# A change to a kernel

A Trainium2 kernel in Tile for eight cores. Each change is traced through the code before it is run; then its result is given, and at the end why.

## The inputs

From the reference program:

~~~python
D_MODEL = 1024
BATCH = 1
SEQ = 256
DEPTH = 2
CHUNK = 64
Q_BLOCK = 128
HEAD_DIM = 64
A_Q_HEADS = D_MODEL // (2 * HEAD_DIM)
A_KV_HEADS = A_Q_HEADS // 4
WINDOW = 128
WINDOW_CHUNKS = WINDOW // CHUNK
B_HEADS = D_MODEL // (2 * HEAD_DIM)
C_HEADS = D_MODEL // HEAD_DIM
MEM_LEN = 256
MEM_HEADS = 4
MEM_HEAD_DIM = D_MODEL // MEM_HEADS
D_FF = 256 * ((8 * D_MODEL // 3 + 255) // 256)
N_EXPERTS = 8
TOP_K = 2
D_EXPERT = 7 * D_MODEL // 2
N_EVEN = (DEPTH + 1) // 2
N_ODD = DEPTH // 2
ALPHA = (2.0 * DEPTH) ** 0.25
BETA = (8.0 * DEPTH) ** -0.25
LN_EPS = 1e-5
FORGET_BIAS_INIT = 3.0
AB_SPLITS = (A_Q_HEADS * HEAD_DIM, A_KV_HEADS * HEAD_DIM, A_KV_HEADS * HEAD_DIM,
             B_HEADS * HEAD_DIM, B_HEADS * HEAD_DIM, B_HEADS * HEAD_DIM)
AB_IN = sum(AB_SPLITS)
AB_OUT = (A_Q_HEADS + B_HEADS) * HEAD_DIM
C_SPLITS = (C_HEADS * HEAD_DIM, C_HEADS * HEAD_DIM, C_HEADS * HEAD_DIM, C_HEADS)
C_IN = sum(C_SPLITS)
C_OUT = C_HEADS * HEAD_DIM
def setup_float32(seed: int = 0) -> dict:
    key = jax.random.key(0)
    ks = jax.random.split(key, 20)
    def nrm(k, shape, scale):
        return jax.random.normal(k, shape, jnp.float32) * scale
    d_inv = D_MODEL ** -0.5
    return {
        "x": nrm(ks[0], (BATCH, SEQ, D_MODEL), 1.0),
        "mem": nrm(ks[1], (BATCH, MEM_LEN, D_MODEL), 1.0),
        "ln_g": 1.0 + nrm(ks[2], (DEPTH, 3, D_MODEL), 0.02),
        "ln_b": nrm(ks[3], (DEPTH, 3, D_MODEL), 0.02),
        "mem_wq": nrm(ks[4], (DEPTH, D_MODEL, D_MODEL), d_inv),
        "mem_wkv": nrm(ks[5], (DEPTH, D_MODEL, 2 * D_MODEL), d_inv),
        "mem_wo": nrm(ks[6], (DEPTH, D_MODEL, D_MODEL), d_inv * BETA),
        "ab_w_in": nrm(ks[7], (N_EVEN, D_MODEL, AB_IN), d_inv),
        "ab_sinks": nrm(ks[8], (N_EVEN, A_Q_HEADS), 1.0),
        "ab_w_out": nrm(ks[9], (N_EVEN, AB_OUT, D_MODEL), AB_OUT ** -0.5 * BETA),
        "c_w_in": nrm(ks[10], (N_ODD, D_MODEL, C_IN), d_inv),
        "c_b_f": FORGET_BIAS_INIT + nrm(ks[11], (N_ODD, C_HEADS), 0.1),
        "c_w_out": nrm(ks[12], (N_ODD, C_OUT, D_MODEL), C_OUT ** -0.5 * BETA),
        "ffn_w_gate": nrm(ks[13], (N_EVEN, D_MODEL, D_FF), d_inv),
        "ffn_w_up": nrm(ks[14], (N_EVEN, D_MODEL, D_FF), d_inv),
        "ffn_w_down": nrm(ks[15], (N_EVEN, D_FF, D_MODEL), D_FF ** -0.5 * BETA),
        "moe_router": nrm(ks[16], (N_ODD, D_MODEL, N_EXPERTS), d_inv),
        "moe_w_gate": nrm(ks[17], (N_ODD, N_EXPERTS, D_MODEL, D_EXPERT), d_inv),
        "moe_w_up": nrm(ks[18], (N_ODD, N_EXPERTS, D_MODEL, D_EXPERT), d_inv),
        "moe_w_down": nrm(ks[19], (N_ODD, N_EXPERTS, D_EXPERT, D_MODEL), D_EXPERT ** -0.5 * BETA),
    }
def setup_float32(seed=0):
    import zlib
    import numpy as np
    out = dict(_drawn_inputs(seed))
    spreads = {}
    factors = {'ab_sinks': 7.991, 'c_b_f': 44.04}
    for name, (base, spread) in spreads.items():
        noise = np.random.default_rng([zlib.crc32(name.encode()), seed]).standard_normal(out[name].shape)
        drawn = base * np.exp(spread * noise) if base else spread * noise
        out[name] = __import__('jax').numpy.asarray(drawn.astype(out[name].dtype))
    for name, factor in factors.items():
        out[name] = (out[name] * factor).astype(out[name].dtype)
    return out
def setup_inputs():
    return {k: jnp.asarray(v).astype(jnp.bfloat16) for k, v in setup_float32(0).items()}
~~~

## The kernel

This version passes the check below.

~~~python
from contextlib import ExitStack
import numpy as np
import concourse.bass as bass
from concourse import mybir
ALL8 = ("core_a", "core_b", "hbm")
G8 = [list(range(8))]
BF = mybir.dt.bfloat16
F32 = mybir.dt.float32
I32 = mybir.dt.int32
U32 = mybir.dt.uint32
ACT = mybir.ActivationFunctionType
ALU = mybir.AluOpType
AX = mybir.AxisListType
ALPHA = 4.0 ** 0.25
EPS = 1e-5
NEG = -1.0e30
def input_shard_spec():
    return {
        "mem_wo": (None, None, ALL8),
        "ab_w_out": (None, None, ALL8),
        "ffn_w_gate": (None, None, ALL8),
        "ffn_w_up": (None, None, ALL8),
        "ffn_w_down": (None, ALL8, None),
        "moe_w_gate": (None, ALL8, None, None),
        "moe_w_up": (None, ALL8, None, None),
        "moe_w_down": (None, ALL8, None, None),
    }
def _np_bf16(a):
    import ml_dtypes
    return np.ascontiguousarray(a.astype(ml_dtypes.bfloat16))
def _const_tables():
    i = np.arange(128)
    smask = np.where(i[:, None] >= i[None, :], NEG, 0.0)
    cmask = np.where(i[None, :] > i[:, None], NEG, 0.0)
    ntri = np.where(i[:, None] >= i[None, :], -1.0, 0.0)
    zero = np.zeros((128, 128))
    rtri = np.where(i[:, None] < i[None, :], 1.0, 0.0)
    iota = np.broadcast_to(np.arange(128.0)[None, :], (128, 128))
    cst = np.concatenate([smask, zero, smask, cmask, zero, cmask, ntri, rtri, iota], axis=1)
    bias = np.full((8, 128, 384), NEG)
    for h in range(8):
        slope = 2.0 ** (-(h + 1.0))
        for q in range(256):
            c, qi = divmod(q, 64)
            for kc in (c - 1, c):
                if kc < 0:
                    continue
                k = np.arange(kc * 64, kc * 64 + 64)
                kj = k - (c - 1) * 64
                v = -slope * np.abs(qi + 64 - kj)
                off = 0 if q < 128 else 128
                bias[h, q % 128, off + k] = v
    return _np_bf16(cst), _np_bf16(bias)
O_SM, O_CM, O_NT, O_RT, O_IO = 0, 384, 768, 896, 1024
N_CST = 1152
NSEM = 23
def kernel(tc, ins, outs):
    nc = tc.nc
    out = outs[0]
    cst_np, bias_np = _const_tables()
    cst_d = nc.inline_tensor(cst_np, name="k_cst")
    id_d = nc.inline_tensor(_np_bf16(np.eye(128)), name="k_id")
    bias_d = nc.inline_tensor(bias_np, name="k_bias")
    e8_d = nc.inline_tensor(np.broadcast_to(np.arange(8, dtype=np.float32)[None, :], (32, 8)).copy(), name="k_e8")
    pid_s = nc.sync.partition_id()
    pid_v = nc.vector.partition_id()
    pid_t = nc.tensor.partition_id()
    SLOTS = 128
    V, S, P, T = nc.vector, nc.scalar, nc.gpsimd, nc.tensor
    def bc(ap, shape):
        return ap.to_broadcast(shape)
    es = ExitStack()
    cp = es.enter_context(tc.sbuf_pool(name="cp", bufs=1))
    wk = es.enter_context(tc.sbuf_pool(name="wk", bufs=1))
    pp = es.enter_context(tc.psum_pool(name="pp", bufs=8))
    def bank(dt=F32, name="pb"):
        return pp.tile([128, 512 if dt == F32 else 1024], dt, name=name, tag="bank")
    EXPLN, SILU = "natural_log_exp_and_others", "silu_and_others"
    ET = mybir.EngineType
    es.enter_context(tc.manual_schedule(engines={ET.PE, ET.Activation, ET.DVE, ET.SP}))
    nc.scalar.preload_act_table_set(EXPLN)
    ident_t = cp.tile([128, 128], BF, name="ident")
    ident = ident_t[:]
    cst = cp.tile([128, N_CST], BF, name="cst")
    abias = cp.tile([128, 384], BF, name="abias")
    ones = cp.tile([128, 128], BF, name="ones")
    nones = cp.tile([128, 128], BF, name="nones")
    lnones = cp.tile([128, 128], BF, name="lnones")
    zeros = cp.tile([128, 512], BF, name="zeros")
    of32 = cp.tile([33, 1], F32, name="of32")
    gb = cp.tile([128, 96], F32, name="gb")
    X = [cp.tile([128, 2048], BF, name="xb%d" % i) for i in range(4)]
    M = [cp.tile([128, 8, 32], BF, name="mx%d" % i) for i in range(2)]
    cmbg = cp.tile([128, 2, 8], BF, name="cmbg")
    pd = cp.tile([128, 2, 8, 4, 32], BF, name="pd")
    def v_o(x):
        return x[:].rearrange("p (r f) -> p r f", r=8)
    def v_rs(x, hf):
        return x[:, hf * 1024:hf * 1024 + 1024].rearrange("p (r c t) -> p r c t", r=8, c=4)
    def v_row(x):
        return x[:].rearrange("p (a d) -> p a d", a=2)
    ar = es.enter_context(tc.sbuf_pool(name="ar", bufs=1))
    def at(kb, shape, name):
        return ar.tile(shape, BF, name=name, offset=int(kb * 1024))
    xrow = [at(2 * i, [128, 1024], "xrow%d" % i) for i in range(2)]
    xT = at(4, [128, 8, 256], "xT")
    win = [at(8 + 2 * i, [128, 8, 128], "win%d" % i) for i in range(3)]
    mrow = [at(24 + 2 * i, [128, 1024], "mrow%d" % i) for i in range(2)]
    mT = at(36, [128, 8, 256], "mT")
    wkv = [(at(14, [128, 8, 256], "wk0"), at(18, [128, 8, 256], "wv0")), (at(40, [128, 8, 256], "wk1"), at(44, [128, 8, 256], "wv1"))]
    wq = [at(28, [128, 8, 256], "wq0"), at(96, [128, 8, 256], "wq1")]
    wo = [at(32, [128, 4, 2, 128], "wo0"), at(100, [128, 4, 2, 128], "wo1")]
    KT = [at(144 + i, [128, 2, 256], "KT%d" % i) for i in range(2)]
    VM = [at(146 + i, [128, 2, 256], "VM%d" % i) for i in range(2)]
    wout = [at(48, [128, 8, 128], "wout0"), at(102, [128, 8, 1024], "wout1")]
    fg = at(72, [128, 8, 352], "fg")
    fu = at(77.5, [128, 8, 352], "fu")
    fd = at(83, [128, 3, 1024], "fd")
    cw = [at(89 + 2 * i, [128, 8, 128], "cw%d" % i) for i in range(3)]
    cwf = at(95, [128, 8, 64], "cwf")
    ld = nc.sync.dma_start
    ld(out=ident_t[:], in_=id_d[:, :])
    for i in range(2):
        ld(out=xrow[i][:], in_=ins["x"][0, i * 128:(i + 1) * 128])
    W = ins["ab_w_in"][0].rearrange("(k p) n -> p k n", p=128)
    for i, (b, sh) in enumerate(((0, 1), (768, 1), (512, 4), (1280, 1), (640, 4), (1792, 1))):
        if i == 4:
            ld(out=cst[:], in_=cst_d[:, :])
            ld(out=abias[:], in_=bias_d[bass.ds(pid_s, 1), :, :].rearrange("a p f -> p (a f)"))
        col = (pid_s // 4) * 64 + b if sh == 4 else pid_s * 64 + b
        ld(out=win[i // 2][:, :, (i % 2) * 64:(i % 2) * 64 + 64], in_=W[:, :, bass.ds(col, 64)])
    sk = cp.tile([128, 1], BF, name="sk")
    ld(out=sk[:], in_=ins["ab_sinks"][0:1, bass.ds(pid_s, 1)].to_broadcast([128, 1]))
    lnr = cp.tile([96, 128], BF, name="lnr")
    ld(out=lnr[0:48, :], in_=ins["ln_g"].rearrange("i l (c p) -> (i l c) p", p=128))
    ld(out=lnr[48:96, :], in_=ins["ln_b"].rearrange("i l (c p) -> (i l c) p", p=128))
    hq = pid_s // 2
    bulk = []
    def add(out_, in_, us=0.8):
        bulk.append((us, lambda: ld(out=out_, in_=in_)))
    def add_k(t, src, n, us):
        st = t.shape[1] // n
        for q in range(n):
            add(t[:, q * st:(q + 1) * st], src[:, q * st:(q + 1) * st], us)
    def add_kv(l):
        kv = ins["mem_wkv"][l].rearrange("(k p) n -> p k n", p=128)
        add_k(wkv[l][0], kv[:, :, bass.ds(hq * 256, 256)], 2, 0.8)
        add_k(wkv[l][1], kv[:, :, bass.ds(hq * 256 + 1024, 256)], 2, 0.8)
    def add_qo(l):
        add_k(wq[l], ins["mem_wq"][l].rearrange("(k p) n -> p k n", p=128)[:, :, bass.ds(hq * 256, 256)], 2, 0.8)
        add(wo[l][:], ins["mem_wo"][l].rearrange("(h p j) n -> p h j n", h=4, j=2))
    for i in range(2):
        add(mrow[i][:], ins["mem"][0, i * 128:(i + 1) * 128])
    add_kv(0)
    W0 = ins["ab_w_out"][0]
    add(wout[0][0:64], W0[0:512].rearrange("(r p) n -> p r n", p=64))
    add(wout[0][64:128], W0[512:1024].rearrange("(r p) n -> p r n", p=64))
    n_w0 = sum(b[0] for b in bulk)
    add_qo(0)
    for t, w in ((fg, "ffn_w_gate"), (fu, "ffn_w_up")):
        add_k(t, ins[w][0].rearrange("(k p) n -> p k n", p=128), 4, 0.55)
    Wd = ins["ffn_w_down"][0]
    add_k(fd[:, 0:2], Wd[0:256].rearrange("(k p) n -> p k n", p=128), 2, 0.8)
    add(fd[0:96, 2], Wd[256:352], 0.6)
    add_kv(1)
    NB = 7
    wgb, wub, wdb = [], [], []
    place = [120, 48, 0, 24, 72, 96, 120]
    def add_block(b):
        f0, o = b * 512, place[b]
        wg_ = at(o, [128, 8, 512], "wg%d" % b)
        wu_ = at(o + 8, [128, 8, 512], "wu%d" % b)
        wd_ = at(o + 16, [128, 4, 1024], "wd%d" % b)
        wgb.append(wg_)
        wub.append(wu_)
        wdb.append(wd_)
        for t, w in ((wg_, "moe_w_gate"), (wu_, "moe_w_up")):
            src = ins[w][0, 0].rearrange("(k p) f -> p k f", p=128)
            add_k(t, src[:, :, f0:f0 + 512], 4, 0.8)
        src = ins["moe_w_down"][0, 0, f0:f0 + 512].rearrange("(k p) n -> p k n", p=128)
        add_k(wd_, src, 4, 0.8)
    cwf2 = cp.tile([128, 8, 2], BF, name="cwf2")
    bfr = cp.tile([33, 1], BF, name="bfr")
    rtb = cp.tile([128, 8, 8], BF, name="rtb")
    e8 = cp.tile([32, 8], F32, name="e8")
    def add_l1():
        W = ins["c_w_in"][0].rearrange("(k p) n -> p k n", p=128)
        add(cwf2[:], W[:, :, bass.ds(pid_s * 2 + 3072, 2)], 0.45)
        for i in range(3):
            add_k(cw[i], W[:, :, bass.ds(pid_s * 128 + 1024 * i, 128)], 2, 0.73)
        add(bfr[0:1, :], ins["c_b_f"][0:1, bass.ds(pid_s * 2, 1)], 0.1)
        add(bfr[32:33, :], ins["c_b_f"][0:1, bass.ds(pid_s * 2 + 1, 1)], 0.1)
        src = ins["c_w_out"][0].rearrange("(r p) n -> p r n", p=128)
        add_k(wout[1], src, 8, 0.8)
        add_qo(1)
        add(rtb[:], ins["moe_router"][0].rearrange("(k p) e -> p k e", p=128), 0.45)
        add(e8[:], e8_d[:, :], 0.1)
    add_block(0)
    add_l1()
    for b in range(1, NB):
        add_block(b)
    def pump(us, gate=None):
        while bulk and us > 0.3:
            t, f = bulk.pop(0)
            us -= t
            d = f()
            if gate is not None:
                tc.add_manual_dep(d.ins, gate.ins.name, mybir.DependencyInfo(mybir.DependencyClass.Sync, mybir.DependencyReason.DATA), reason="pace")
    V.memset(zeros[:], 0.0)
    V.memset(ones[:], 1.0)
    V.memset(nones[:], -1.0)
    V.memset(lnones[:], 1.0 / 1024.0)
    V.memset(of32[:], 1.0)
    V.memset(bfr[:], 0.0)
    P.memset(cwf[:], 0.0)
    skf = cp.tile([128, 1], F32, name="skf")
    pump(n_w0)
    xall = [t[:] for t in X] + [t[:] for t in M] + [cmbg[:]]
    coll = tc.collective(replica_groups=G8, sems=NSEM, shared_outs=xall)
    cc = coll.__enter__()
    sems = list(cc.sems)
    def exch(dst, src, **pat):
        s = sems.pop(0)
        inc = cc.remote_dma_broadcast_einops(dst, src, remote_sem=s, **pat)
        cc.wait_inc(s, inc, acquire=[dst])
    def a2a(dst, src):
        exch(dst[:], src[:], rearrange="R p S t -> S p R t")
    def gather_h(x, hb):
        for hf in range(2):
            exch(v_rs(x, hf), hb[:, hf * 4:hf * 4 + 4], repeat="R p c t -> S p R c t")
    def h_of(x):
        return lambda k: v_rs(x, k // 4)[:, :, k % 4, :]
    def gather_o(x, o):
        exch(v_o(x), o[:], repeat="R p f -> S p R f")
    def redscat(x, hf):
        exch(v_rs(x, hf), pd[:, hf], rearrange="R p S c t -> S p R c t")
    def warm(n):
        if n:
            pw = bank(name="pwarm")
            for _ in range(n):
                T.matmul(pw[:], zeros[:, 0:128], zeros[:], start=True, stop=True)
    def transposes(src_of, dst_of, rows, name):
        pa_, pb_ = bank(BF, name + "a"), bank(BF, name + "b")
        for k in range(8):
            b_, i_ = (pa_, k) if k < 5 else (pb_, k - 5)
            T.transpose(b_[0:rows, i_ * 128:(i_ + 1) * 128], src_of(k), ident)
        g = V.tensor_copy(dst_of(0, 5), pa_[0:rows, 0:640].rearrange("p (k t) -> p k t", k=5))
        S.copy(dst_of(5, 8), pb_[0:rows, 0:384].rearrange("p (k t) -> p k t", k=3))
        return g
    W_A2A, W_AG, W_LN1, W_LN2 = 3, 6, 3, 9
    warm(5)
    for j in range(2):
        transposes(lambda k: xrow[j][:, k * 128:(k + 1) * 128], lambda a, b: xT[:, a:b, j * 128:(j + 1) * 128], 128, "pxT")
    def g_of(i, l):
        o = (i * 3 + l) * 8
        return gb[:, o:o + 8]
    def b_of(i, l):
        o = 48 + (i * 3 + l) * 8
        return gb[:, o:o + 8]
    def layer_norm(hres, mix, i, l, want_f32=True, fill_pe=None, table=None, send=None, after_sq=None, wl=(0, 0)):
        sh = [128, 8, 32]
        g, b = g_of(i, l), b_of(i, l)
        r = wk.tile(sh, F32, name="ln_r", tag="k1", bufs=6)
        V.scalar_tensor_tensor(r[:], hres[:], ALPHA, mix, ALU.mult, ALU.add)
        rr = wk.tile(sh, BF, name="ln_rr", tag="k1", bufs=6)
        V.tensor_copy(rr[:], r[:])
        rq = wk.tile(sh, BF, name="ln_rq", tag="k1", bufs=6)
        S.square(rq[:], r[:])
        if after_sq:
            after_sq()
        warm(wl[0])
        pm, pq_ = bank(name="pmean"), bank(name="psq")
        for t_, x_ in ((pm, rr), (pq_, rq)):
            for c in range(8):
                T.matmul(t_[:, 0:32], lnones[:], x_[:, c, :], start=(c == 0), stop=(c == 7))
        fp_ = fill_pe[0]() if fill_pe else None
        warm(wl[1])
        mq = wk.tile([128, 32], F32, name="ln_mq")
        V.tensor_copy(mq[:], pm[:, 0:32])
        m2 = wk.tile([128, 32], F32, name="ln_m2")
        S.square(m2[:], mq[:])
        y = wk.tile(sh, F32, name="ln_y", tag="k1", bufs=6)
        V.tensor_sub(y[:], r[:], bc(mq[:].unsqueeze(1), sh))
        var = wk.tile([128, 32], F32, name="ln_var")
        V.tensor_sub(var[:], pq_[:, 0:32], m2[:])
        V.tensor_scalar(var[:], var[:], 0.0, EPS, ALU.max, ALU.add)
        S.activation(var[:], var[:], ACT.Ln)
        rstd = wk.tile([128, 32], F32, name="ln_rstd")
        S.activation(rstd[:], var[:], ACT.Exp, scale=-0.5)
        V.tensor_mul(y[:], y[:], bc(g.unsqueeze(2), sh))
        V.tensor_mul(y[:], y[:], bc(rstd[:].unsqueeze(1), sh))
        hb = wk.tile(sh, BF, name="hb", tag="k1", bufs=6)
        gate = V.tensor_add(hb[:], y[:], bc(b.unsqueeze(2), sh))
        if table:
            nc.scalar.preload_act_table_set(table)
        if send:
            send(hb, gate)
        h = None
        if want_f32:
            h = wk.tile(sh, F32, name="hres", bufs=2)
            V.tensor_add(h[:], y[:], bc(b.unsqueeze(2), sh))
        if fill_pe:
            fill_pe[1](fp_)
        return h, hb, gate
    def col_proj(w_of, rhs_of, mx, npump, filler=None):
        ps = bank(name="pproj")
        for r in range(8):
            T.matmul(ps[:, 0:256], w_of(r), rhs_of(r), start=(r == 0), stop=(r == 7))
        mo = wk.tile([128, 8, 32], BF, name="mo", tag="h", bufs=8)
        g = V.tensor_copy(mo[:].rearrange("p s t -> p (s t)"), ps[:, 0:256])
        a2a(mx, mo)
        pump(npump, g)
        if filler is not None:
            filler()
        return mx[:]
    def mem_t():
        for i in range(2):
            transposes(lambda k: mrow[i][:, k * 128:(k + 1) * 128], lambda a, b: mT[:, a:b, i * 128:(i + 1) * 128], 128, "pmT")
    def mem_k(l):
        ps = bank(name="pmk")
        for jc in range(2):
            for k in range(8):
                T.matmul(ps[:, jc * 256:jc * 256 + 256], wkv[l][0][:, k, jc * 128:jc * 128 + 128], mT[:, k, :], start=(k == 0), stop=(k == 7))
        return ps
    def mem_k_out(l, ps):
        S.mul(KT[l][:].rearrange("p j m -> p (j m)"), ps[:], 1.0 / 16.0)
    def mem_v(l):
        ps = bank(name="pmv")
        for mi in range(2):
            for k in range(8):
                T.matmul(ps[:, mi * 256:mi * 256 + 256], mT[:, k, mi * 128:mi * 128 + 128], wkv[l][1][:, k, :], start=(k == 0), stop=(k == 7))
        return ps
    def mem_v_out(l, ps):
        V.tensor_copy(VM[l][:].rearrange("p j m -> p (j m)"), ps[:])
    pgu = []
    s4 = (pid_t % 2) * 4
    def mem_attn(l, xh, xo, mx, np2, np3):
        hv = h_of(xh)
        pq = bank(name="pmq")
        for jc in range(2):
            for k in range(8):
                T.matmul(pq[:, jc * 128:jc * 128 + 128], wq[l][:, k, jc * 128:jc * 128 + 128], hv(k)[:, bass.ds(s4, 4), :], start=(k == 0), stop=(k == 7))
        qm = wk.tile([128, 256], BF, name="ma_q", tag="h", bufs=8)
        V.tensor_copy(qm[:], pq[:, 0:256])
        warm(1)
        ps = bank(name="pms")
        for jc in range(2):
            T.matmul(ps[:, 0:256], qm[:, jc * 128:jc * 128 + 128], KT[l][:, jc, :], start=(jc == 0), stop=(jc == 1))
        nm = wk.tile([128, 1], F32, name="ma_nm")
        V.tensor_reduce(nm[:], ps[:, 0:256], AX.X, ALU.max, negate=True)
        p = wk.tile([128, 256], BF, name="ma_p", tag="h", bufs=8)
        sm = wk.tile([128, 1], F32, name="ma_s")
        S.activation(p[:], ps[:, 0:256], ACT.Exp, bias=nm[:, 0:1], accum_out=sm[:])
        V.reciprocal(sm[:], sm[:])
        V.tensor_scalar_mul(p[:], p[:], sm[:, 0:1])
        warm(5)
        pt = bank(BF, "pmaT")
        for i in range(2):
            T.transpose(pt[:, i * 128:(i + 1) * 128], p[:, i * 128:(i + 1) * 128], ident)
        pT = wk.tile([128, 256], BF, name="ma_pT", tag="h", bufs=8)
        V.tensor_copy(pT[:], pt[:, 0:256])
        po = bank(name="pmo")
        for jc in range(2):
            for mi in range(2):
                T.matmul(po[:, jc * 128:jc * 128 + 128], VM[l][:, mi, jc::2], pT[:, mi * 128:mi * 128 + 128], start=(mi == 0), stop=(mi == 1))
        om = wk.tile([128, 256], BF, name="ma_o", tag="h", bufs=8)
        g = V.tensor_copy(om[:], po[:, 0:256])
        gather_o(xo, om)
        pump(np2, g)
        warm(9)
        if l == 1:
            for i in range(2):
                pgu.append((bank(name="pmg%d" % i), bank(name="pmu%d" % i)))
                for t_ in pgu[i]:
                    V.memset(t_[:], 0.0)
        ov = xo[:].rearrange("p (r j t) -> p r j t", r=8, j=2)
        return col_proj(lambda r: wo[l][:, r // 2, r % 2, :], lambda r: ov[:, (r // 2) * 2:(r // 2) * 2 + 2, r % 2, :], mx, np3)
    def rs_half(x, hf, ps=None):
        if ps is None:
            ps = bank(name="prs")
        for r in range(8):
            T.matmul(ps[:, hf * 128:hf * 128 + 128], ident, v_rs(x, hf)[:, r], start=(r == 0), stop=(r == 7))
        return ps
    def rs_view(ps):
        return ps[:, 0:256].rearrange("p (c t) -> p c t", c=8)
    warm(3)
    qT = wk.tile([128, 256], BF, name="qT", tag="h", bufs=8)
    kT = wk.tile([128, 256], BF, name="kT", tag="h", bufs=8)
    for half in range(2):
        if half:
            warm(2)
        pq = bank(name="pqk")
        for k in range(8):
            T.matmul(pq[:, 0:256], win[half][:, k, :], xT[:, k, :], start=(k == 0), stop=(k == 7))
        if half:
            V.tensor_copy(kT[:], pq[:, 0:256])
        else:
            S.mul(qT[:], pq[:, 0:256], 0.125)
    warm(3)
    pO = bank(name="pO")
    pz = bank(name="pz")
    pc = bank(name="pc")
    pa = bank(name="pa")
    pv = bank(name="pv")
    sm3 = cst[:, O_SM:O_SM + 384]
    T.matmul(pz[:, 0:384], ident, sm3, start=True, stop=False)
    T.matmul(pa[:, 0:384], ident, abias[:], start=True, stop=False)
    T.matmul(pc[:, 0:384], ident, sm3, start=True, stop=False)
    def sb_scores(t, last):
        T.matmul(t[:, 0:256], kT[64:128, 0:128], qT[64:128, 0:256], start=False, stop=False)
        T.matmul(t[:, 256:384], kT[64:128, 128:256], qT[64:128, 128:256], start=False, stop=last)
    sb_scores(pz, True)
    T.matmul(pa[:, 0:128], qT[0:64, 0:128], kT[0:64, 0:128], start=False, stop=False)
    T.matmul(pa[:, 128:384], qT[0:64, 128:256], kT[0:64, 0:256], start=False, stop=True)
    sb_scores(pc, False)
    ab = wk.tile([128, 384], F32, name="sb_ab", tag="s1", bufs=4)
    S.activation(ab[:], pz[:, 0:384], ACT.Abs)
    ee = wk.tile([128, 384], F32, name="sb_e", tag="s1", bufs=4)
    S.activation(ee[:], ab[:], ACT.Exp, scale=-1.0)
    ll = wk.tile([128, 384], F32, name="sb_l", tag="s1", bufs=4)
    S.activation(ll[:], ee[:], ACT.Ln, bias=1.0)
    V.tensor_copy(skf[:], sk[:])
    m = wk.tile([128, 2], F32, name="sm_m", bufs=2)
    nm = wk.tile([128, 2], F32, name="sm_nm", bufs=2)
    V.reduce_max(m[:, 0:1], pa[:, 0:128], axis=AX.X)
    V.reduce_max(m[:, 1:2], pa[:, 128:384], axis=AX.X)
    V.tensor_scalar(nm[:], m[:], skf[:, 0:1], -1.0, ALU.max, ALU.mult)
    for j in range(2):
        for k in range(8):
            T.matmul(pv[:, j * 128:(j + 1) * 128], xT[:, k, j * 128:(j + 1) * 128], win[2][:, k, :], start=(k == 0), stop=(k == 7))
    sp = wk.tile([128, 384], F32, name="sb_sp", tag="s1", bufs=4)
    V.scalar_tensor_tensor(sp[:], pz[:, 0:384], 0.0, ll[:], ALU.max, ALU.add)
    hi = wk.tile([128, 384], BF, name="sb_hi", tag="at", bufs=6)
    V.tensor_copy(hi[:], sp[:])
    lo = wk.tile([128, 384], BF, name="sb_lo", tag="at", bufs=6)
    V.tensor_sub(lo[:], sp[:], hi[:])
    p = wk.tile([128, 384], BF, name="sm_p", tag="at", bufs=6)
    sm = wk.tile([128, 2], F32, name="sm_s", bufs=2)
    e = wk.tile([128, 2], F32, name="sm_e")
    S.activation(e[:], nm[:], ACT.Exp, bias=skf[:, 0:1])
    S.activation(p[:, 0:128], pa[:, 0:128], ACT.Exp, bias=nm[:, 0:1], accum_out=sm[:, 0:1])
    S.activation(p[:, 128:384], pa[:, 128:384], ACT.Exp, bias=nm[:, 1:2], accum_out=sm[:, 1:2])
    ntri = cst[:, O_NT:O_NT + 128]
    for t in (hi, lo):
        T.matmul(pc[:, 0:384], ntri, t[:], start=False, stop=False)
        T.matmul(pc[:, 128:256], nones[:], t[:, 256:384], start=False, stop=(t is lo))
    v = wk.tile([128, 2, 128], BF, name="v", tag="h", bufs=8)
    S.copy(v[:].rearrange("p j n -> p (j n)"), pv[:, 0:256])
    aa = wk.tile([128, 384], BF, name="sb_a", tag="at", bufs=6)
    S.activation(aa[:], pc[:, 0:384], ACT.Exp)
    rd = wk.tile([128, 2], F32, name="sm_r", bufs=2)
    V.tensor_add(sm[:], sm[:], e[:])
    V.reciprocal(rd[:], sm[:])
    pn = wk.tile([128, 384], BF, name="sm_pn", tag="at", bufs=6)
    V.tensor_scalar_mul(pn[:, 0:128], p[:, 0:128], rd[:, 0:1])
    V.tensor_scalar_mul(pn[:, 128:384], p[:, 128:384], rd[:, 1:2])
    pt = bank(BF, "ppT")
    for i in range(3):
        T.transpose(pt[:, i * 128:(i + 1) * 128], pn[:, i * 128:(i + 1) * 128], ident)
    pT = wk.tile([128, 384], BF, name="sm_pT", tag="at", bufs=6)
    V.tensor_copy(pT[:], pt[:, 0:384])
    T.matmul(pO[64:128, 0:256], v[:, 0, 64:128], aa[:, 0:256], start=True, stop=False)
    T.matmul(pO[64:128, 128:256], v[:, 1, 64:128], aa[:, 256:384], start=False, stop=True)
    T.matmul(pO[0:64, 0:128], v[:, 0, 0:64], pT[:, 0:128], start=True, stop=True)
    T.matmul(pO[0:64, 128:256], v[:, 0, 0:64], pT[:, 128:256], start=True, stop=False)
    T.matmul(pO[0:64, 128:256], v[:, 1, 0:64], pT[:, 256:384], start=False, stop=True)
    oT = wk.tile([128, 256], BF, name="oT", tag="h", bufs=8)
    g = V.tensor_copy(oT[:], pO[:, 0:256])
    gather_o(X[0], oT)
    pump(2.9, g)
    hres = wk.tile([128, 8, 32], F32, name="hres", bufs=2)
    V.tensor_copy(hres[:], xT[:, :, bass.ds(pid_v * 32, 32)])
    ps = bank(BF, "plnT")
    T.transpose(ps[:, 0:96], lnr[:], ident[0:96, 0:96])
    V.tensor_copy(gb[:], ps[:, 0:96])
    mem_t()
    warm(4)
    k0 = []
    mix = col_proj(lambda r: wout[0][:, r, :], lambda r: v_o(X[0])[:, r, :], M[0], 3.9, lambda: k0.append(mem_k(0)))
    def sender(x, n):
        def f(hb, gate):
            gather_h(x, hb)
            pump(n, gate)
        return f
    h1, _, _ = layer_norm(hres, mix, 0, 0, wl=(0, 7), fill_pe=(lambda: mem_v(0), lambda ps: mem_v_out(0, ps)), send=sender(X[1], 5.5), after_sq=lambda: mem_k_out(0, k0[0]))
    mix = mem_attn(0, X[1], X[2], M[1], 2.2, 4.4)
    h2, _, _ = layer_norm(h1, mix, 0, 1, wl=(10, W_LN2 + 5), table=SILU, send=sender(X[3], 8.6))
    hv = h_of(X[3])
    av = wk.tile([128, 3, 256], BF, name="ffn_a", tag="r2k", bufs=2)
    for f in range(3):
        fp = 128 if f < 2 else 96
        pg = bank(name="pgu")
        for i, w in enumerate((fg, fu)):
            for k in range(8):
                T.matmul(pg[0:fp, i * 256:i * 256 + 256], w[:, k, f * 128:f * 128 + fp], hv(k), start=(k == 0), stop=(k == 7))
        sg = wk.tile([128, 256], F32, name="ffn_s", tag="s1", bufs=4)
        S.activation(sg[0:fp, :], pg[0:fp, 0:256], ACT.Silu)
        V.tensor_mul(av[0:fp, f, :], sg[0:fp, :], pg[0:fp, 256:512])
    pdn = {}
    def down(m, fs):
        if m not in pdn:
            pdn[m] = bank(name="pdn")
        dst = pdn[m][:, 0:256]
        for f in fs:
            fp = 128 if f < 2 else 96
            T.matmul(dst, fd[0:fp, f, m * 128:(m + 1) * 128], av[0:fp, f, :], start=(f == 0), stop=(f == 2))
        return dst
    for m in range(4):
        down(m, (0, 1))
    for m in range(8):
        src = down(m, (2,) if m < 4 else (0, 1, 2)).rearrange("p (s t) -> p s t", s=8)
        g = (V.tensor_copy if m % 2 else S.copy)(pd[:, m // 4, :, m % 4, :], src)
        if m % 4 == 3:
            redscat(X[0], m // 4)
            pump(5.8 if m == 7 else 0.8, g)
    nc.scalar.preload_act_table_set(EXPLN)
    prs = rs_half(X[0], 0)
    k1 = mem_k(1)
    rs_half(X[0], 1, prs)
    h3, _, _ = layer_norm(h2, rs_view(prs), 0, 2, wl=(W_LN1, 7), fill_pe=(lambda: mem_v(1), lambda ps: mem_v_out(1, ps)), send=sender(X[1], 11.2), after_sq=lambda: mem_k_out(1, k1))
    hv = h_of(X[1])
    V.tensor_copy(cwf[:, :, 0:1], cwf2[:, :, 0:1])
    V.tensor_copy(cwf[:, :, 32:33], cwf2[:, :, 1:2])
    bff = cp.tile([33, 1], F32, name="bff")
    V.tensor_copy(bff[:], bfr[:])
    pf = bank(name="pf")
    for k in range(8):
        T.matmul(pf[0:64, 0:256], cwf[:, k, :], hv(k), start=(k == 0), stop=(k == 7))
    yf = wk.tile([33, 256], F32, name="f_y", tag="s1", bufs=4)
    V.tensor_scalar_add(yf[:], pf[0:33, 0:256], bff[:, 0:1])
    fa = wk.tile([33, 256], F32, name="f_a", tag="s1", bufs=4)
    S.activation(fa[:], yf[:], ACT.Abs)
    fe = wk.tile([33, 256], F32, name="f_e", tag="s1", bufs=4)
    S.activation(fe[:], fa[:], ACT.Exp, scale=-1.0)
    fl = wk.tile([33, 256], F32, name="f_l", tag="s1", bufs=4)
    S.activation(fl[:], fe[:], ACT.Ln, bias=1.0)
    qT = wk.tile([128, 256], BF, name="qT", tag="h", bufs=8)
    kT = wk.tile([128, 256], BF, name="kT", tag="h", bufs=8)
    pqs = []
    for half in range(2):
        pq = bank(name="pqk")
        for k in range(8):
            T.matmul(pq[:, 0:256], cw[half][:, k, :], hv(k), start=(k == 0), stop=(k == 7))
        pqs.append(pq)
    S.mul(qT[:], pqs[0][:, 0:256], 0.125)
    nlf = wk.tile([33, 256], F32, name="f_n", tag="s2", bufs=2)
    V.scalar_tensor_tensor(nlf[:], yf[:], 0.0, fl[:], ALU.min, ALU.subtract)
    ncum = wk.tile([33, 256], F32, name="f_c", tag="s2", bufs=2)
    V.tensor_tensor_scan(ncum[:], bc(of32[0:33, 0:1], [33, 256]), nlf[:], 0.0, ALU.mult, ALU.subtract)
    V.tensor_copy(kT[:], pqs[1][:, 0:256])
    nch = wk.tile([33, 256], BF, name="f_h", tag="s2", bufs=2)
    V.tensor_copy(nch[:], ncum[:])
    ncl = wk.tile([33, 256], BF, name="f_lo")
    V.tensor_sub(ncl[:], ncum[:], nch[:])
    pO = bank(name="pO")
    pv = bank(name="pv")
    for k in range(8):
        T.matmul(pv[:, 0:256], cw[2][:, k, :], hv(k), start=(k == 0), stop=(k == 7))
    vT = wk.tile([128, 256], BF, name="vT", tag="h", bufs=8)
    S.copy(vT[:], pv[:, 0:256])
    pzs = [bank(name="pz"), bank(name="pz")]
    for h in range(2):
        T.matmul(pzs[h][:, 0:384], ident, cst[:, O_CM:O_CM + 384], start=True, stop=False)
    for h in range(2):
        lo_, hi_ = 64 * h, 64 * h + 64
        T.matmul(pzs[h][:, 0:128], qT[lo_:hi_, 0:128], kT[lo_:hi_, 0:128], start=False, stop=False)
        T.matmul(pzs[h][:, 128:384], qT[lo_:hi_, 128:256], kT[lo_:hi_, 0:256], start=False, stop=False)
    pv = bank(BF, "pvT")
    for j in range(2):
        T.transpose(pv[:, j * 128:(j + 1) * 128], vT[:, j * 128:(j + 1) * 128], ident)
    v = wk.tile([128, 2, 128], BF, name="v", tag="h", bufs=8)
    for h in range(2):
        for c_ in (nch, ncl):
            T.matmul(pzs[h][:, 0:128], ones[32 * h:32 * h + 1, :], c_[32 * h:32 * h + 1, 0:128], start=False, stop=False)
            T.matmul(pzs[h][:, 128:384], ones[32 * h:32 * h + 1, :], c_[32 * h:32 * h + 1, :], start=False, stop=(c_ is ncl))
    V.tensor_copy(v[:].rearrange("p j n -> p (j n)"), pv[:, 0:256])
    def fox_scores(h):
        pz = pzs[h]
        m = wk.tile([128, 2], F32, name="sm_m", bufs=2)
        V.reduce_max(m[:, 0:1], pz[:, 0:128], axis=AX.X)
        V.reduce_max(m[:, 1:2], pz[:, 128:384], axis=AX.X)
        nm = wk.tile([128, 2], F32, name="sm_nm", bufs=2)
        V.tensor_scalar_mul(nm[:], m[:], -1.0)
        p = wk.tile([128, 384], BF, name="sm_p", tag="at", bufs=6)
        sm = wk.tile([128, 2], F32, name="sm_s", bufs=2)
        S.activation(p[:, 0:128], pz[:, 0:128], ACT.Exp, bias=nm[:, 0:1], accum_out=sm[:, 0:1])
        S.activation(p[:, 128:384], pz[:, 128:384], ACT.Exp, bias=nm[:, 1:2], accum_out=sm[:, 1:2])
        return p, sm
    def fox_out(h, p, sm):
        rd = wk.tile([128, 2], F32, name="sm_r", bufs=2)
        V.reciprocal(rd[:], sm[:])
        pn = wk.tile([128, 384], BF, name="sm_pn", tag="at", bufs=6)
        V.tensor_scalar_mul(pn[:, 0:128], p[:, 0:128], rd[:, 0:1])
        V.tensor_scalar_mul(pn[:, 128:384], p[:, 128:384], rd[:, 1:2])
        pt = bank(BF, "ppT")
        for i in range(3):
            T.transpose(pt[:, i * 128:(i + 1) * 128], pn[:, i * 128:(i + 1) * 128], ident)
        pT = wk.tile([128, 384], BF, name="sm_pT", tag="at", bufs=6)
        (V.tensor_copy if h else S.copy)(pT[:], pt[:, 0:384])
        o = pO[64 * h:64 * h + 64]
        vh = v[:, :, 64 * h:64 * h + 64]
        T.matmul(o[:, 0:128], vh[:, 0], pT[:, 0:128], start=True, stop=True)
        T.matmul(o[:, 128:256], vh[:, 0], pT[:, 128:256], start=True, stop=False)
        T.matmul(o[:, 128:256], vh[:, 1], pT[:, 256:384], start=False, stop=True)
    s0 = fox_scores(0)
    s1 = fox_scores(1)
    fox_out(0, *s0)
    fox_out(1, *s1)
    oT = wk.tile([128, 256], BF, name="oT", tag="h", bufs=8)
    g = V.tensor_copy(oT[:], pO[:, 0:256])
    exch(M[0][:], oT[:].rearrange("p (s t) -> p s t", s=8), rearrange="R p S t -> S p R t")
    pump(5.8, g)
    warm(W_A2A)
    ps = bank(name="pproj")
    for m in range(8):
        for r in range(8):
            T.matmul(ps[:, m * 32:m * 32 + 32], wout[1][:, r, m * 128:(m + 1) * 128], M[0][:, r, :], start=(r == 0), stop=(r == 7))
    mix = ps[:, 0:256].rearrange("p (c t) -> p c t", c=8)
    h4, _, _ = layer_norm(h3, mix, 1, 0, wl=(W_LN1, W_LN2 + 5), send=sender(X[3], 5.8))
    rtf = cp.tile([128, 8, 8], F32, name="rtf")
    V.tensor_copy(rtf[:], rtb[:])
    mix = mem_attn(1, X[3], X[0], M[1], 2.4, 5.0)
    h5, h5b, g5 = layer_norm(h4, mix, 1, 1, wl=(10, W_LN2))
    row = wk.tile([32, 1024], BF, name="row", tag="r2k", bufs=2)
    g = transposes(lambda k: h5b[:, k, :], lambda a, b: row[:, a * 128:b * 128].rearrange("p (k t) -> p k t", k=b - a), 32, "prow")
    exch(v_row(X[1]), row[:], repeat="R (a t) d -> S (R t) a d", sizes={"a": 2, "t": 16})
    plg = bank(name="plg")
    for k in range(8):
        T.matmul(plg[0:32, 0:8], h5[:, k, :], rtf[:, k, :], start=(k == 0), stop=(k == 7))
    mx = wk.tile([32, 8], F32, name="mx")
    mi = wk.tile([32, 8], U32, name="mi")
    lg = wk.tile([32, 8], F32, name="lg")
    V.tensor_copy(lg[:], plg[0:32, 0:8])
    V.max(mx[:], lg[:])
    V.max_index(mi[:], mx[:], lg[:])
    dd = wk.tile([32, 2], F32, name="dd")
    V.tensor_sub(dd[:, 0:1], mx[:, 1:2], mx[:, 0:1])
    S.activation(dd[:, 1:2], dd[:, 0:1], ACT.Exp)
    nc.scalar.preload_act_table_set(SILU)
    mif = wk.tile([32, 8], F32, name="mif")
    V.tensor_copy(mif[:], mi[:])
    oh = wk.tile([32, 2, 8], F32, name="oh")
    for i in range(2):
        V.tensor_scalar(oh[:, i, :], e8[:], mif[:, i:i + 1], None, ALU.is_equal)
    g2 = wk.tile([32, 2], F32, name="g2")
    V.tensor_scalar_add(g2[:, 0:1], dd[:, 1:2], 1.0)
    V.reciprocal(g2[:, 1:2], g2[:, 0:1])
    cmb = wk.tile([32, 8], F32, name="cmb")
    V.scalar_tensor_tensor(cmb[:], oh[:, 1, :], dd[:, 1:2], oh[:, 0, :], ALU.mult, ALU.add)
    cmbb = wk.tile([32, 8], BF, name="cmbb")
    g = V.tensor_scalar_mul(cmbb[:], cmb[:], g2[:, 1:2])
    exch(cmbg[:], cmbb[:], repeat="R (a t) e -> S (R t) a e", sizes={"a": 2, "t": 16})
    pump(1e6, g)
    rowall = v_row(X[1])
    mine = cmbg[:, :, bass.ds(pid_v, 1)].rearrange("p a e -> p (a e)")
    mskb = wk.tile([128, 2], BF, name="mskb")
    V.tensor_scalar(mskb[:], mine, 0.0, None, ALU.is_gt)
    msk = wk.tile([128, 2], F32, name="msk")
    V.tensor_scalar(msk[:], mine, 0.0, None, ALU.is_gt)
    warm(11)
    pr = bank(name="prank")
    T.matmul(pr[:, 0:2], cst[:, O_RT:O_RT + 128], mskb[:], start=True, stop=False)
    T.matmul(pr[:, 1:2], ones[:], mskb[:, 0:1], start=False, stop=True)
    T.matmul(pr[:, 4:5], ones[:], mskb[:, 0:1], start=True, stop=False)
    T.matmul(pr[:, 4:5], ones[:], mskb[:, 1:2], start=False, stop=True)
    cmbs = wk.tile([128, 2], F32, name="cmbs")
    V.tensor_copy(cmbs[:], mine)
    rank = wk.tile([128, 4], F32, name="rank")
    V.tensor_copy(rank[:, 0:2], pr[:, 0:2])
    cnti = wk.tile([1, 3], I32, name="cnti")
    cntf = wk.tile([1, 3], F32, name="cntf")
    V.tensor_scalar(cntf[:, 0:1], pr[0:1, 4:5], -float(SLOTS), 0.0, ALU.add, ALU.max)
    V.tensor_scalar(cntf[:, 1:2], pr[0:1, 4:5], 1.0, float(SLOTS), ALU.max, ALU.min)
    V.tensor_scalar(cntf[:, 2:3], cntf[:, 0:1], 1.0, None, ALU.max)
    iota = cst[:, O_IO:O_IO + 128]
    loads = {}
    def moe_pass(sb, weights):
        Sg = wk.tile([128, 2, 128], BF, name="Sg", tag="h", bufs=8)
        Sc = wk.tile([128, 2, 128], BF, name="Sc", tag="h", bufs=8)
        if sb:
            V.tensor_scalar_add(rank[:, 0:2], rank[:, 0:2], -float(SLOTS))
        for a in range(2):
            V.tensor_scalar(Sg[:, a, 0:SLOTS], iota[:, 0:SLOTS], rank[:, a:a + 1], msk[:, a:a + 1], ALU.is_equal, ALU.mult)
        if sb == 0:
            V.tensor_copy(cnti[:], cntf[:])
        py = [bank(name="py0"), bank(name="py1")]
        for q in range(2):
            T.matmul(py[q][:], zeros[:, 0:128], zeros[:], start=True, stop=False, skip_group_check=True)
        xg = wk.tile([128, 8, 128], BF, name="xg", tag="r2k", bufs=2)
        for q in range(2):
            ps = bank(name="pxg")
            for k in range(4):
                kk = q * 4 + k
                for a in range(2):
                    T.matmul(ps[:, k * 128:(k + 1) * 128], rowall[:, a, kk * 128:(kk + 1) * 128], Sg[:, a, :], start=(a == 0), stop=(a == 1))
            (V.tensor_copy if q else S.copy)(xg[:, q * 4:q * 4 + 4, :].rearrange("p k t -> p (k t)"), ps[:])
        reg = nc.tensor.value_load(cnti[0:1, 1 + sb:2 + sb], min_val=1, max_val=SLOTS)
        shreg = nc.tensor.shape_register(0)
        nc.tensor.move_shape([shreg], [[(1, reg)]])
        if sb == 0:
            loads["more"] = nc.values_load_multi_w_load_instructions(cnti[0:1, 0:1], min_val=0, max_val=128)[1][0]
        def dyn(ap):
            return ap.shape_from_register(shreg)
        def block_down(b, wd_, ma):
            for m in range(8):
                for f in range(4):
                    T.matmul(dyn(py[m // 4][:, (m % 4) * 128:(m % 4) * 128 + 128]), wd_[:, f, m * 128:(m + 1) * 128], dyn(ma[:, f * 128:(f + 1) * 128]), start=False, stop=(b == NB - 1 and f == 3), skip_group_check=True)
        last = None
        for b in range(NB):
            pg, pu = pgu[b % 2]
            wg_, wu_, wd_ = weights(b)
            for ps, w in ((pg, wg_), (pu, wu_)):
                for f in range(4):
                    for k in range(8):
                        T.matmul(dyn(ps[:, f * 128:(f + 1) * 128]), w[:, k, f * 128:(f + 1) * 128], dyn(xg[:, k, :]), start=(k == 0), stop=(k == 7))
            sg = wk.tile([128, 512], F32, name="moe_s", tag="s1", bufs=4)
            S.activation(sg[:], pg[:], ACT.Silu)
            ma = wk.tile([128, 512], BF, name="moe_a", tag="k1", bufs=6)
            V.tensor_mul(ma[:], sg[:], pu[:])
            if last is not None:
                block_down(b - 1, *last)
            last = (wd_, ma)
            if b == 1:
                for a in range(2):
                    V.tensor_scalar(Sc[:, a, 0:SLOTS], iota[:, 0:SLOTS], rank[:, a:a + 1], cmbs[:, a:a + 1], ALU.is_equal, ALU.mult)
                pst = bank(BF, "pScT")
                for a in range(2):
                    T.transpose(pst[:, a * 128:(a + 1) * 128], Sc[:, a, :], ident)
                ScT = wk.tile([128, 8, 2, 16], BF, name="ScT", tag="h", bufs=8)
                for a in range(2):
                    V.tensor_copy(ScT[:, :, a, :], pst[:, a * 128:(a + 1) * 128].rearrange("p (r t) -> p r t", r=8))
        block_down(NB - 1, *last)
        nc.scalar.preload_act_table_set(EXPLN)
        ysbs, yrs = [], []
        for q in range(2):
            ysb = wk.tile([128, 4, 128], BF, name="ysb", tag="k1", bufs=6)
            (V.tensor_copy if q else S.copy)(ysb[:].rearrange("p k t -> p (k t)"), py[q][:])
            ysbs.append(ysb)
        for q in range(2):
            pyt = bank(BF, "pyT")
            for m in range(4):
                T.transpose(pyt[:, m * 128:(m + 1) * 128], ysbs[q][:, m, :], ident)
            yr = wk.tile([128, 512], BF, name="yr", tag="k1", bufs=6)
            (V.tensor_copy if q else S.copy)(yr[:], pyt[:, 0:512])
            yrs.append(yr)
        for q in range(2):
            for mp in range(2):
                ps = bank(name="psc")
                for mi_ in range(2):
                    m = mp * 2 + mi_
                    T.matmul(ps[:, mi_ * 256:mi_ * 256 + 256], yrs[q][:, m * 128:(m + 1) * 128], ScT[:].rearrange("p r a t -> p (r a t)"), start=True, stop=True)
                src = ps[:].rearrange("p (m s t) -> p m s t", m=2, s=8)
                dst = pd[:, q, :, mp * 2:mp * 2 + 2, :].rearrange("p s m t -> p m s t")
                if sb:
                    V.tensor_add(dst, dst, src)
                else:
                    (V.tensor_copy if mp else S.copy)(dst, src)
    moe_pass(0, lambda b: (wgb[b], wub[b], wdb[b]))
    def again(b):
        t = (wgb[4 + b % 3], wub[4 + b % 3], wdb[4 + b % 3])
        for t_, w in zip(t[0:2], ("moe_w_gate", "moe_w_up")):
            ld(out=t_[:], in_=ins[w][0, 0].rearrange("(k p) f -> p k f", p=128)[:, :, b * 512:b * 512 + 512])
        ld(out=t[2][:], in_=ins["moe_w_down"][0, 0, b * 512:b * 512 + 512].rearrange("(k p) n -> p k n", p=128))
        return t
    with tc.If(loads["more"] > 0):
        moe_pass(1, again)
    for q in range(2):
        redscat(X[2], q)
    warm(3)
    prs = rs_half(X[2], 0)
    rs_half(X[2], 1, prs)
    _, h6b, _ = layer_norm(h5, rs_view(prs), 1, 2, want_f32=False, wl=(W_LN1, W_LN2))
    orow = wk.tile([32, 1024], BF, name="orow", tag="r2k", bufs=2)
    transposes(lambda k: h6b[:, k, :], lambda a, b: orow[:, a * 128:b * 128].rearrange("p (k t) -> p k t", k=b - a), 32, "pout")
    outall = v_row(X[3])
    exch(outall, orow[:], repeat="R (a t) d -> S (R t) a d", sizes={"a": 2, "t": 16})
    for a in range(2):
        nc.sync.dma_start(out=out[0].rearrange("(r a t) d -> a r t d", r=8, a=2)[a], in_=outall[:, a, :])
    coll.__exit__(None, None, None)
    es.close()
~~~

## The check

Each version is built for the chip and then run in the instruction-level simulator with its race detector on. The run must end, and the outputs must be finite and agree with the reference within bounds. A version can fail by a data race, a semaphore race, a deadlock, NaN or inf, wrong values, a read of memory that it has not written, or a refusal by the build. The simulator fills memory that was never written with NaN and refuses most reads of bytes that still belong to an earlier tile. Tile gives a tile its slot at its first write; tiles of one tag take their slots in the order in which the code first writes them, while other ready work may be reordered; a deadlock over slots is found when the kernel is built.

## Change 1, to the kernel above

~~~diff
--- before.py
+++ after.py
@@ -680,7 +680,7 @@
         if sb:
             V.tensor_scalar_add(rank[:, 0:2], rank[:, 0:2], -float(SLOTS))
         for a in range(2):
-            V.tensor_scalar(Sg[:, a, 0:SLOTS], iota[:, 0:SLOTS], rank[:, a:a + 1], msk[:, a:a + 1], ALU.is_equal, ALU.mult)
+            V.tensor_scalar(Sg[:, a, :], iota, rank[:, a:a + 1], msk[:, a:a + 1], ALU.is_equal, ALU.mult)
         if sb == 0:
             V.tensor_copy(cnti[:], cntf[:])
         py = [bank(name="py0"), bank(name="py1")]
@@ -705,10 +705,7 @@
             for m in range(8):
                 for f in range(4):
                     T.matmul(dyn(py[m // 4][:, (m % 4) * 128:(m % 4) * 128 + 128]), wd_[:, f, m * 128:(m + 1) * 128], dyn(ma[:, f * 128:(f + 1) * 128]), start=False, stop=(b == NB - 1 and f == 3), skip_group_check=True)
-        last = None
-        for b in range(NB):
-            pg, pu = pgu[b % 2]
-            wg_, wu_, wd_ = weights(b)
+        def gate_up(pg, pu, wg_, wu_):
             for ps, w in ((pg, wg_), (pu, wu_)):
                 for f in range(4):
                     for k in range(8):
@@ -717,19 +714,37 @@
             S.activation(sg[:], pg[:], ACT.Silu)
             ma = wk.tile([128, 512], BF, name="moe_a", tag="k1", bufs=6)
             V.tensor_mul(ma[:], sg[:], pu[:])
-            if last is not None:
-                block_down(b - 1, *last)
-            last = (wd_, ma)
-            if b == 1:
-                for a in range(2):
-                    V.tensor_scalar(Sc[:, a, 0:SLOTS], iota[:, 0:SLOTS], rank[:, a:a + 1], cmbs[:, a:a + 1], ALU.is_equal, ALU.mult)
-                pst = bank(BF, "pScT")
-                for a in range(2):
-                    T.transpose(pst[:, a * 128:(a + 1) * 128], Sc[:, a, :], ident)
-                ScT = wk.tile([128, 8, 2, 16], BF, name="ScT", tag="h", bufs=8)
-                for a in range(2):
-                    V.tensor_copy(ScT[:, :, a, :], pst[:, a * 128:(a + 1) * 128].rearrange("p (r t) -> p r t", r=8))
-        block_down(NB - 1, *last)
+            return ma
+        def scatter_mat():
+            for a in range(2):
+                V.tensor_scalar(Sc[:, a, :], iota, rank[:, a:a + 1], cmbs[:, a:a + 1], ALU.is_equal, ALU.mult)
+            pst = bank(BF, "pScT")
+            for a in range(2):
+                T.transpose(pst[:, a * 128:(a + 1) * 128], Sc[:, a, :], ident)
+            ScT = wk.tile([128, 8, 2, 16], BF, name="ScT", tag="h", bufs=8)
+            for a in range(2):
+                V.tensor_copy(ScT[:, :, a, :], pst[:, a * 128:(a + 1) * 128].rearrange("p (r t) -> p r t", r=8))
+            return ScT
+        if sb == 0:
+            last = None
+            for b in range(NB):
+                ma = gate_up(*pgu[b % 2], wgb[b], wub[b])
+                if last is not None:
+                    block_down(b - 1, *last)
+                last = (wdb[b], ma)
+                if b == 1:
+                    ScT = scatter_mat()
+            block_down(NB - 1, *last)
+        else:
+            ScT = scatter_mat()
+            t = (wgb[6], wub[6], wdb[6])
+            with tc.For_i(0, NB) as i:
+                for t_, w in zip(t[0:2], ("moe_w_gate", "moe_w_up")):
+                    ld(out=t_[:], in_=ins[w][0, 0].rearrange("(k p) f -> p k f", p=128)[:, :, bass.ds(i * 512, 512)])
+                ld(out=t[2][:], in_=ins["moe_w_down"][0, 0].rearrange("(b k p) n -> p b k n", p=128, k=4)[:, bass.ds(i, 1)].rearrange("p b k n -> p (b k) n"))
+                block_down(0, t[2], gate_up(*pgu[0], t[0], t[1]))
+            for q in range(2):
+                T.matmul(py[q][:], zeros[:, 0:128], zeros[:], start=False, stop=True, skip_group_check=True)
         nc.scalar.preload_act_table_set(EXPLN)
         ysbs, yrs = [], []
         for q in range(2):
@@ -756,14 +771,8 @@
                 else:
                     (V.tensor_copy if mp else S.copy)(dst, src)
     moe_pass(0, lambda b: (wgb[b], wub[b], wdb[b]))
-    def again(b):
-        t = (wgb[4 + b % 3], wub[4 + b % 3], wdb[4 + b % 3])
-        for t_, w in zip(t[0:2], ("moe_w_gate", "moe_w_up")):
-            ld(out=t_[:], in_=ins[w][0, 0].rearrange("(k p) f -> p k f", p=128)[:, :, b * 512:b * 512 + 512])
-        ld(out=t[2][:], in_=ins["moe_w_down"][0, 0, b * 512:b * 512 + 512].rearrange("(k p) n -> p k n", p=128))
-        return t
     with tc.If(loads["more"] > 0):
-        moe_pass(1, again)
+        moe_pass(1, None)
     for q in range(2):
         redscat(X[2], q)
     warm(3)
~~~

### Trace

1. The diff, in order.
 - Hunk 1: the `Sg` write drops `0:SLOTS`. It touches a tile of tag "h", plus `iota`, `rank` and `msk`.
 - Hunk 2: the head of the block loop becomes `gate_up(pg, pu, wg_, wu_)`. It touches the `pgu` banks, `xg`, tags "s1" and "k1".
 - Hunk 3: `gate_up` returns `ma`; the `Sc`/`ScT` block becomes `scatter_mat()`. Pass 0 keeps a Python loop over `NB`. Pass 1 becomes `with tc.For_i(0, NB) as i`, with three dynamic loads into `wgb[6]`, `wub[6]`, `wdb[6]`, one `gate_up` on `pgu[0]`, and `block_down(0, ...)`. Two zero matmuls with `stop=True` on `py` follow.
 - Hunk 4: `again` goes, and the call is `moe_pass(1, None)`.

2. `Sg` and `Sc` slices. `SLOTS = 128`, and `iota = cst[:, O_IO:O_IO + 128]`. `Sg[:, a, 0:128]` is `Sg[:, a, :]` of a `[128, 2, 128]` tile, and `iota[:, 0:128]` is `iota`. The bytes and operands are the same, so this closes.

3. Pass 0, by hand.
 - b=0: `gate_up(*pgu[0], wgb[0], wub[0])`; `last` is None; `last = (wdb[0], ma)`.
 - b=1: `gate_up` on `pgu[1]`, `block_down(0, wdb[0], ma0)`, then `scatter_mat`.
 - b=3: `pgu[1]`, then `block_down(2, ...)`.
 - b=6: `pgu[0]`, `block_down(5, ...)`; after the loop `block_down(6, wdb[6], ma6)`, where `b == NB - 1 and f == 3` gives `stop=True`.
 The instruction order equals the old one. `*pgu[b % 2]` unpacks as (pg, pu), matching the parameters.

4. Does each name resolve? `xg`, `dyn`, `Sc`, `py` are locals of `moe_pass`, bound before the nested functions are called. `ScT` is local to `scatter_mat` and returned; both branches bind it in `moe_pass` before the scatter at the end reads `ScT[:]`. `weights` is no longer read, so `None` is harmless. The loop variable `i` is not captured by another function, and the `i` in `wgb[6]` indexing is not involved. `gate_up` uses `sg` and `ma` as its own locals.

5. Pass 1's scatter matrix. It now comes before the block loop rather than after the second block. It needs `rank` lowered by 128: `V.tensor_scalar_add(rank[:, 0:2], ...)` stands at the start of `moe_pass` under `if sb`. `cmbs` was written before either pass. `Sc` is wholly written for a=0 and 1, and the transposes read it after. `ScT` is wholly written, 8 x 16 columns for each a. Values match the old second pass.

6. PSUM banks. Could the early `pst` overfill eight? Four `pgu` banks and two `py` banks leave two. The two `pxg` banks are freed once `xg` is copied out; `pst` then needs one, and is freed after the `ScT` copies. No tile in the loop takes a bank. `pgu[1]` has its last use in pass 0 now, which only frees banks sooner. No cycle over slots arises here.

7. The dynamic loads. `moe_w_gate` per core is `[1, 1, 1024, 3584]`; `p k f` gives `[128, 8, 3584]`. `bass.ds(i * 512, 512)` covers 0..511 at i=0, 1536..2047 at i=3, 3072..3583 at i=6: within 3584, and shape `[128, 8, 512]` equals the tile. `moe_w_down` `[3584, 1024]` as `(b k p)` with k=4, p=128 gives b=7; `ds(i, 1)` leaves `[128, 1, 4, 1024]`. Can b and k be merged? b has size 1, as in the bias load's `"a p f -> p (a f)"` after `ds(pid_s, 1)`, so the merge has one stride, 128 x 1024 elements. Row i*512 + k*128 + p is the row the static slice gave. The issuing engine is sync, plain copy, no cast.

8. Who still owns `wgb[6]`? `place[6]` is 120, the area of block 0; block 6 was written there later, so it is the newest tile at that offset. Its pass 0 readers are b=6's gate, up and down matmuls. The loop's DMA is a new write to the tile, for which Tile orders the write after those readers. No later tile is placed at 120..144.

9. Reuse between trips. The load of trip i+1 overwrites `t` while trip i's matmuls may still run. Unlike Python unrolling, this is one traced body. The default back edge of `For_i` drains and holds an all-engine barrier, so trip i's PE reads finish before trip i+1's loads issue. Within the trip, the matmuls wait on the DMA as ordinary reads after writes. The same barrier covers `pgu[0]`, `sg` and `ma`.

10. Accumulation into `py`. The zero matmul with `start=True` sets the bits over all 512 columns of each bank. Trip 0 adds block 0, trip 3 adds block 3, trip 6 adds block 6, all `start=False`. With b passed as 0, no trip sets `stop`. Does a group left open matter? The two added matmuls add zeros x zeros = 0 with `stop=True`, over `[128, 512]`; the Trainium skill's PSUM page says `last_mm` acts like flag 0 on the chip. So the sum is unchanged. They have K=128, `zeros[:, 0:128]` stationary, bf16: legal.

11. Columns outside the shape register. Pass 1's count is `max(cnt - 128, 0)` raised to at least 1. `pg` and `pu` columns beyond it hold pass 0's finite values or the memset zeros, so Silu and the product read written data. `block_down` reads only `dyn` columns of `ma`, and other `py` columns stay 0. `shreg` is set before the loop and nothing in the body rewrites it.

12. Slots inside the loop. `sg` is "s1" with 4 slots, `ma` "k1" with 6; one of each per body, last read by `tensor_mul` and by `block_down`. Neither outlives the trip. `xg` ("r2k"), `Sg`, `Sc` and `ScT` ("h") are written before the loop, and only `xg` is read inside.

13. Loop inside `If` under a manual schedule. The engines reach the body by the loaded `more`, and the trip count 0..6 is constant on all. The barrier is within one core, so other cores with different `more` are not awaited; the preceding gathers of `X[1]` and `cmbg` were already waited on because `rank` and `xg` need them. How the builder treats loop semaphore resets there is not printed.

14. Weighing. Pass 0 is unchanged, and pass 1 computes the same sums with the same indices. The riskiest new access is the reload of `wgb[6]`, `wub[6]` and `wdb[6]` in each trip, closed by the back edge's drain and barrier. The residual risk is a builder objection to the loop inside the conditional, which no printed line shows. The forecast is a pass.

Verdict before the run: it passes the check (chance of passing: 77 in 100).

### Result

The version passed the check.

## Why change 1 passed

A near version read memory that it had not written, or went out of bounds:

~~~text
concourse.bass_interp.WorkerFailure: Worker process crashed during simulation: 1 (exit code 1), 2 (exit code 1), 3 (exit code 1), 4 (exit code 1), 5 (exit code 1), 6 (exit code 1), 7 (exit code 1), 8 (exit code 1)
Worker 1 raised RuntimeError: Attempt to read data for sbuf tensor Sg_1486 (id: 215) accessed memory that's potentially conflicting with
- vT_994 (line 559, id: 154)
(The other workers' errors are in this exception's `raised`, and on stderr.)
~~~

From that version to this one (the hunks that bear on the fault; 2 others are left out):

~~~diff
--- before.py
+++ after.py
@@ -66,5 +66,5 @@
     pid_v = nc.vector.partition_id()
     pid_t = nc.tensor.partition_id()
-    SLOTS = 48
+    SLOTS = 128
     V, S, P, T = nc.vector, nc.scalar, nc.gpsimd, nc.tensor
     def bc(ap, shape):
@@ -681,5 +681,5 @@
             V.tensor_scalar_add(rank[:, 0:2], rank[:, 0:2], -float(SLOTS))
         for a in range(2):
-            V.tensor_scalar(Sg[:, a, 0:SLOTS], iota[:, 0:SLOTS], rank[:, a:a + 1], msk[:, a:a + 1], ALU.is_equal, ALU.mult)
+            V.tensor_scalar(Sg[:, a, :], iota, rank[:, a:a + 1], msk[:, a:a + 1], ALU.is_equal, ALU.mult)
         if sb == 0:
             V.tensor_copy(cnti[:], cntf[:])
@@ -718,17 +715,35 @@
             ma = wk.tile([128, 512], BF, name="moe_a", tag="k1", bufs=6)
             V.tensor_mul(ma[:], sg[:], pu[:])
-            if last is not None:
-                block_down(b - 1, *last)
-            last = (wd_, ma)
-            if b == 1:
-                for a in range(2):
-                    V.tensor_scalar(Sc[:, a, 0:SLOTS], iota[:, 0:SLOTS], rank[:, a:a + 1], cmbs[:, a:a + 1], ALU.is_equal, ALU.mult)
-                pst = bank(BF, "pScT")
-                for a in range(2):
-                    T.transpose(pst[:, a * 128:(a + 1) * 128], Sc[:, a, :], ident)
-                ScT = wk.tile([128, 8, 2, 16], BF, name="ScT", tag="h", bufs=8)
-                for a in range(2):
-                    V.tensor_copy(ScT[:, :, a, :], pst[:, a * 128:(a + 1) * 128].rearrange("p (r t) -> p r t", r=8))
-        block_down(NB - 1, *last)
+            return ma
+        def scatter_mat():
+            for a in range(2):
+                V.tensor_scalar(Sc[:, a, :], iota, rank[:, a:a + 1], cmbs[:, a:a + 1], ALU.is_equal, ALU.mult)
+            pst = bank(BF, "pScT")
+            for a in range(2):
+                T.transpose(pst[:, a * 128:(a + 1) * 128], Sc[:, a, :], ident)
+            ScT = wk.tile([128, 8, 2, 16], BF, name="ScT", tag="h", bufs=8)
+            for a in range(2):
+                V.tensor_copy(ScT[:, :, a, :], pst[:, a * 128:(a + 1) * 128].rearrange("p (r t) -> p r t", r=8))
+            return ScT
+        if sb == 0:
+            last = None
+            for b in range(NB):
+                ma = gate_up(*pgu[b % 2], wgb[b], wub[b])
+                if last is not None:
+                    block_down(b - 1, *last)
+                last = (wdb[b], ma)
+                if b == 1:
+                    ScT = scatter_mat()
+            block_down(NB - 1, *last)
+        else:
+            ScT = scatter_mat()
+            t = (wgb[6], wub[6], wdb[6])
+            with tc.For_i(0, NB) as i:
+                for t_, w in zip(t[0:2], ("moe_w_gate", "moe_w_up")):
+                    ld(out=t_[:], in_=ins[w][0, 0].rearrange("(k p) f -> p k f", p=128)[:, :, bass.ds(i * 512, 512)])
+                ld(out=t[2][:], in_=ins["moe_w_down"][0, 0].rearrange("(b k p) n -> p b k n", p=128, k=4)[:, bass.ds(i, 1)].rearrange("p b k n -> p (b k) n"))
+                block_down(0, t[2], gate_up(*pgu[0], t[0], t[1]))
+            for q in range(2):
+                T.matmul(py[q][:], zeros[:, 0:128], zeros[:], start=False, stop=True, skip_group_check=True)
         nc.scalar.preload_act_table_set(EXPLN)
         ysbs, yrs = [], []
~~~

The place that could most easily break is the one-hot tile `Sg`, whose matmul reads all 128 columns per half: `rowall[:, a, kk * 128:(kk + 1) * 128], Sg[:, a, :]`. Here `Sg[:, a, :]` is written from the 128-column `iota`, for a = 0 and 1, so every byte read has a writer.

The near version has `SLOTS = 48` and writes only `Sg[:, a, 0:SLOTS]`. Columns 48 to 127 of each half, 80 of 128, keep what the slot held before. Its message names `Sg_1486` and `vT_994`. Both carry tag "h" with `bufs=8`. If the slots rotate, `vT` is the third "h" tile of the second layer and pass 0's `Sg` the eleventh, eight later, so the same slot is likely. The rule comes from the check: most reads of bytes that still belong to an earlier tile are refused.

`Sc` too had 48 columns written and 128 read, by `T.transpose(pst[:, a * 128:(a + 1) * 128], Sc[:, a, :], ident)`. The message does not reach it (not run); `scatter_mat` writes all of it.

In the kernel before change 1, `SLOTS = 128` already made `0:SLOTS` the whole tile.

The new loop rests on the default `For_i` back edge, a drain and all-engine barrier, between one trip's reads of `wgb[6]` and the next trip's load.

On a chip. No chip run of this version is shown, and a pass in the simulator leaves that open.

The trace in hindsight. The forecast was right. Step 2 decided the point that the near version shows: `Sg[:, a, 0:128]` is `Sg[:, a, :]`. Step 9 closed the reload of the weights.

Step 4 is false in "the `i` in `wgb[6]` indexing": that index is the constant 6 and holds no `i`. Step 13 is false in "the trip count 0..6": those are the indices; `NB = 7` gives seven trips.

The result settles step 13's open doubt for the build: the loop inside `tc.If(loads["more"] > 0)` is accepted. Whether any core had more than 128 tokens is not printed, so the pass does not show that the loop's reloads and sums were executed.

To carry over. When a slot-count constant bounds a tile's write, as `SLOTS` does for `Sg` and `Sc`, check that the matmul or transpose reading the tile covers no more columns than were written. When blocks move into a `For_i` that reloads one buffer, name what separates one trip's reads from the next trip's load.
